# A change to a kernel

A Trainium2 kernel in raw Bass. Each change is traced through the code before it is run; then its result is given, and at the end why.

## The inputs

From the reference program:

~~~python
D_MODEL = 1024
BATCH = 1
SEQ = 128
DEPTH = 2
DEC_BATCH = 1
DEC_SEQ = 1024
PAST_LEN = 128
GRID_W = 64
N_MIXERS = 2
EXPAND = 2
D_INNER = EXPAND * D_MODEL
N_HEADS = 8
HEAD_DIM = D_INNER // (2 * N_HEADS)
V_DIM = 2 * HEAD_DIM
AXIS_DIM = HEAD_DIM // 2
ROPE_BASE = 10000.0
N_FOURIER_GROUPS = 8
FOURIER_GROUP_DIM = D_INNER // N_FOURIER_GROUPS
N_FOURIER_LAYERS = (DEPTH + 1) // 2
N_ATTN_LAYERS = DEPTH // 2
Q_BLOCK = 128
EPS = 1e-6
LAMBDA_STD = 0.1
kernel_name = 'hybrid_fnet_diffattn_dit_step'
_drawn_inputs = setup_inputs
def setup_inputs(seed: int = 0) -> dict:
    key = jax.random.key(seed)
    ks = jax.random.split(key, 19)
    nrm = jax.random.normal
    f32 = jnp.float32
    return {
        'x_prompt': nrm(ks[0], (BATCH, SEQ, D_MODEL), f32),
        'x_sample': nrm(ks[1], (DEC_BATCH, DEC_SEQ, D_MODEL), f32),
        'cache_k': nrm(ks[2], (DEC_BATCH, N_ATTN_LAYERS, PAST_LEN, N_HEADS, 2 * HEAD_DIM), f32),
        'cache_v': nrm(ks[3], (DEC_BATCH, N_ATTN_LAYERS, PAST_LEN, N_HEADS, V_DIM), f32),
        'c': nrm(ks[4], (DEC_BATCH, D_MODEL), f32),
        'c_ctx': nrm(ks[5], (D_MODEL,), f32),
        'norm_g': 1.0 + 0.01 * nrm(ks[6], (DEPTH, D_MODEL), f32),
        'w_ada': 0.5 * D_MODEL ** -0.5 * nrm(ks[7], (DEPTH, D_MODEL, 3 * D_MODEL), f32),
        'b_ada': 0.01 * nrm(ks[8], (DEPTH, 3 * D_MODEL), f32),
        'w_in_fourier': D_MODEL ** -0.5 * nrm(ks[9], (N_FOURIER_LAYERS, D_MODEL, 2 * D_INNER), f32),
        'w_out_fourier': D_INNER ** -0.5 * nrm(ks[10], (N_FOURIER_LAYERS, D_INNER, D_MODEL), f32),
        'w_in_attn': D_MODEL ** -0.5 * nrm(ks[11], (N_ATTN_LAYERS, D_MODEL, 4 * D_INNER), f32),
        'w_out_attn': D_INNER ** -0.5 * nrm(ks[12], (N_ATTN_LAYERS, D_INNER, D_MODEL), f32),
        'lam_q1': LAMBDA_STD * nrm(ks[13], (N_ATTN_LAYERS, HEAD_DIM), f32),
        'lam_k1': LAMBDA_STD * nrm(ks[14], (N_ATTN_LAYERS, HEAD_DIM), f32),
        'lam_q2': LAMBDA_STD * nrm(ks[15], (N_ATTN_LAYERS, HEAD_DIM), f32),
        'lam_k2': LAMBDA_STD * nrm(ks[16], (N_ATTN_LAYERS, HEAD_DIM), f32),
        'subln_g': 1.0 + 0.01 * nrm(ks[17], (N_ATTN_LAYERS, V_DIM), f32),
        'final_norm_g': 1.0 + 0.01 * nrm(ks[18], (D_MODEL,), f32),
    }
def setup_inputs(seed=0):
    import zlib
    import numpy as np
    out = dict(_drawn_inputs(seed))
    spreads = {}
    factors = {'cache_k': 7.531,
     'cache_v': 6.55,
     'norm_g': 5.907,
     'b_ada': 4.032,
     'lam_q1': 64.0,
     'lam_k1': 64.0,
     'lam_q2': 7.231,
     'lam_k2': 7.907,
     'subln_g': 63.831,
     'final_norm_g': 32.638}
    for name, (base, spread) in spreads.items():
        noise = np.random.default_rng([zlib.crc32(name.encode()), seed]).standard_normal(out[name].shape)
        drawn = base * np.exp(spread * noise) if base else spread * noise
        out[name] = __import__('jax').numpy.asarray(drawn.astype(out[name].dtype))
    for name, factor in factors.items():
        out[name] = (out[name] * factor).astype(out[name].dtype)
    return out
~~~

## The kernel

This version passes the check below. Parts that the changes do not touch are left out, as marked.

~~~python
import math
from contextlib import ExitStack
import numpy as np
import concourse.bass as bass
from concourse import mybir
F32 = mybir.dt.float32
F32R = mybir.dt.float32r
ALU = mybir.AluOpType
ACT = mybir.ActivationFunctionType
AX = mybir.AxisListType
P = 128
D = 1024
DT = D // P
NS = 1024
NP = 128
T = NS + NP
CH = 384
NCH = T // CH
TT = T // P
H = 8
E = 2048
ET = E // P
UC = 256
# ... lines 24 to 29 left out
SPEC = 580
# ... lines 31 to 35 left out
BANK = 512
# ... lines 37 to 50 left out
class InverseRms:
    def __init__(self, sh, sem, ps, name, first, stop, sum_bank, banks):
        self.sh, self.ps, self.first, self.stop, self.sum_bank, self.banks = sh, ps, first, stop, sum_bank, banks
        self.summed, self.rooted, self.inverted, self.spread, self.done = (
            sem(f"{name}_rms_{n}") for n in ("summed", "rooted", "inverted", "spread", "done"))
# ... lines 56 to 73 left out
    def copies(self, act):
        for k, bank in enumerate(self.banks):
            c = self.first // NCH + k
            act.wait_ge(self.spread, k + 1)
            act.copy(self.sh.ss[:, c * CH:(c + 1) * CH], self.ps[:, bank, 0:CH]).then_inc(self.done, 1)
# ... lines 79 to 81 left out
class HeadTiles:
    def __init__(self, nc, sh, q_d, k_d, past_k, v_d, past_v, g_d, y_d):
# ... lines 84 to 86 left out
        for s in range(2):
            for what, size, into in (("q", NS, self.q), ("k", KEYS, self.k)):
                pair = []
# ... lines 90 to 100 left out
        for part in range(2):
# ... lines 102 to 106 left out
        for part in range(2):
# ... lines 108 to 110 left out
class ProjectTiles:
# ... lines 112 to 138 left out
    def load_x(self, eng, x_src, c):
        tok = slice(c * CH, (c + 1) * CH)
        into = self.x_late[:, :, :] if c == NCH - 1 else self.x[:, :, tok]
        eng.dma_start(into, x_src.rearrange("d p t -> p d t")[:, :, tok]).then_inc(self.x_in[c], 16)
# ... lines 143 to 146 left out
    def split_hi(self, act, n, b, s=0, rows=slice(0, DT)):
        cols = slice(b * P, (b + 1) * P)
        act.wait_ge(self.raw_in[n % 2], 16 * (n // 2) + 16)
        act.copy(self.w[s][0][:, rows, cols], self.raw(n)[:, rows, cols]).then_inc(self.w_hi_done, 1)
# ... lines 151 to 190 left out
def modulated_gate(nc, sh, fold, x_in, cond, w_ada, b_ada, norm_g, lam_in, subln, final_g, ident, w_src, g_d, w_u):
    with ExitStack() as ctx:
        def at(name, shape, offset, dt=F32):
            return nc.alloc_sbuf_tensor_at(f"g_{name}", shape, dt, offset=sh.base + offset)
        def sem(name):
            return sh.own(nc.alloc_semaphore(f"g_{name}"))
# ... lines 197 to 214 left out
        ps = ctx.enter_context(nc.psum_tensor("g_ps", [P, 8, BANK], F32))
# ... lines 216 to 229 left out
        rms_summed, rms_rooted, rms_inverted, rms_spread, rms_done = (
            sem(f"rms_{n}") for n in ("summed", "rooted", "inverted", "spread", "done"))
# ... lines 232 to 263 left out
        def _(sp):
            sp.dma_start(cnd[:], cond).then_inc(cond_in, 16)
            sp.dma_start(wada0[:, 0, :], w_ada[0, 0][:, 0:2 * D]).then_inc(wada0_in[0], 16)
            sp.dma_start(x[:, 0, 0:T], x_in[0]).then_inc(x_tile_in[0], 16)
# ... lines 268 to 270 left out
            for k in range(1, DT):
                sp.dma_start(wada0[:, k, :], w_ada[0, k][:, 0:2 * D]).then_inc(wada0_in[k], 16)
                sp.dma_start(x[:, k, 0:T], x_in[k]).then_inc(x_tile_in[k], 16)
# ... lines 274 to 301 left out
        def _(pe):
# ... lines 303 to 319 left out
            for j in range(2 * DT):
                if j * P % BANK == 0:
                    pe.wait_ge(row_out, j * P // BANK + 1)
# ... lines 323 to 371 left out
        def _(act):
            act.wait_ge(cond_in, 16)
            act.activation(sh.cond[:], cnd[:], ACT.Silu).then_inc(silu_done, 1)
            for k in range(DT):
# ... lines 376 to 378 left out
                act.activation(sq[:, k % 2, :], x[:, k, 0:T], ACT.Square).then_inc(sq_done, 1)
            act.wait_ge(lam_mm, 1)
            act.activation(elam[:, :], ps[:, LAM, 0:2], ACT.Exp).then_inc(lam_exp, 1)
            def split_hi(n):
# ... lines 383 to 385 left out
                act.copy(w_hi[:, n % 2].rearrange("p d c -> p (d c)"), w_raw[:, n % 2, :]).then_inc(hi_ready[n % 2], 1)
# ... lines 387 to 390 left out
            for c in range(NCH):
                act.wait_ge(rms_spread, c + 1)
                act.copy(sh.ss[:, c * CH:(c + 1) * CH], ps[:, SPREAD[c], 0:CH]).then_inc(rms_done, 1)
# ... lines 394 to 415 left out
        def _(dve):
            dve.wait_ge(small_in, 16 * 6)
            dve.tensor_tensor(lam2[:, :], lam4[:, 0:4:2], lam4[:, 1:4:2], ALU.mult).then_inc(lam_prod, 1)
            dve.tensor_scalar(sh.subln[:, :], sh.subln[:, :], 1.0 - LAM_INIT, None, ALU.mult).then_inc(subln_done, 1)
# ... lines 420 to 427 left out
            for q in range(NQ):
                dve.tensor_copy(rows[:, q * BANK:(q + 1) * BANK], ps[0:2, q, :]).then_inc(row_out, 1)
# ... lines 430 to 442 left out
            dve.scalar_tensor_tensor(sc, sc, 1.0, sh.norm_g[:, 0], ALU.add, ALU.mult).then_inc(mod_ready, 1)
# ... lines 444 to 487 left out
            def step(op):
                steps[0] += 1
                op.then_inc(fold_step, 1)
            def settle():
                dve.wait_ge(fold_step, steps[0])
# ... lines 493 to 535 left out
            dve.scalar_tensor_tensor(scale, scale, 1.0, sh.norm_g[:, 1], ALU.add, ALU.mult).then_inc(modulated, 1)
# ... lines 537 to 540 left out
def project(nc, sh, tiles, x_src, x_stored, rope, out, kept_d, past, ahead, heads):
    LAYER = 1
    ROPE, GATE = 2 * H, H
    UNITS = ROPE + GATE
# ... lines 545 to 560 left out
    with ExitStack() as ctx:
        def at(name, shape, offset, dt=F32):
            return nc.alloc_sbuf_tensor_at(f"p1_{name}", shape, dt, offset=sh.base + offset)
        def sem(name):
            return sh.own(nc.alloc_semaphore(f"p1_{name}"))
# ... lines 566 to 569 left out
        turned = at("turned", [P, 2, T], 67584)
# ... lines 571 to 591 left out
        ps = ctx.enter_context(nc.psum_tensor("p1_ps", [P, 8, BANK], F32))
# ... lines 593 to 625 left out
        own_scored, own_maxed, own_expd, own_inverted, own_weighed, own_combined, own_turned = (
            sem(f"own_{n}") for n in ("scored", "maxed", "expd", "inverted", "weighed", "combined", "turned"))
# ... lines 628 to 633 left out
        def near(n):
# ... lines 635 to 640 left out
        def _(sp):
# ... lines 642 to 647 left out
            def store_turned(n):
                name = "qk"[n // H]
                for b in range(2):
                    sp.wait_ge(cut_hi_done, 2 * n + b + 1)
                    for c in range(2):
                        rows = slice(64 * c, 64 * c + 64)
                        sp.dma_start(out[f"{name}_hi"][n % H, c, b], cut_hi[rows, b, :].bitcast(F32)).then_inc(hi_stored, 16)
                        if name == "k":
                            sp.dma_start(out["new_k"][n % H, c, b], made_x[n % 2][rows, b, NS:T]).then_inc(k_stored[n % 2], 16)
# ... lines 657 to 680 left out
            def load_own_keys(n):
                s = n % 2
                for own, src in zip(own_qk, (heads.q_d, heads.k_d)):
                    for tile, part in zip(own, src):
                        sp.dma_start(tile[:, s].bitcast(F32), part[n].rearrange("c p t -> p c t")[:, :, NS:T]).then_inc(own_keys_in[s], 16)
            def load_own_gate(n):
                sp.dma_start(own_g[:, n % 2], heads.g_d[n][:, :, NS:T]).then_inc(own_in[n % 2], 16)
            def store_own(n):
                sp.wait_ge(own_gated, n + 1)
                sp.dma_start(heads.y_d[n][:, :, NS:T], own_y[:, n % 2]).then_inc(own_out[n % 2], 16)
# ... lines 691 to 707 left out
            sp.wait_ge(proj_done, made(UNITS - 1, "near_far"))
# ... lines 709 to 712 left out
            for j in range(H):
# ... lines 714 to 732 left out
                for x, into in ((v_hi, v_out[0]), (v_lo, v_out[1])):
                    sp.dma_start(into[:, 0:VA - 1], x[:, 0:VA - 1].bitcast(F32)).then_inc(v_stored[0], 16)
                    sp.dma_start(into[:, TT - 1], x[:, TT - 1].bitcast(F32)).then_inc(v_stored[0], 16)
# ... lines 736 to 743 left out
                for x, into in ((v_hi, v_out[0]), (v_lo, v_out[1])):
                    sp.dma_start(into[:, VA - 1:TT - 1], x[:, VA - 1:TT - 1].bitcast(F32)).then_inc(v_stored[1], 16)
# ... lines 746 to 749 left out
        def _(pe):
# ... lines 751 to 807 left out
            def values(j):
                p, i = j % 2, j // 2
                w_hi, w_lo = tiles.w[p]
                if j == 0:
                    pe.wait_ge(w_lo_done, v_ready(0) - 1)
                    pe.wait_ge(evicted, moved(UNITS - 1, "near_near"))
                    pe.wait_ge(combined, summed(UNITS - 1, "near_far"))
                else:
                    pe.wait_ge(w_lo_done, v_ready(j))
                if j == 1:
                    pe.wait_ge(evicted, moved(UNITS - 1, "late1"))
# ... lines 819 to 868 left out
        def _(act):
            def mixed_hi(m):
                if m in (0, 3):
                    act.copy(t_hi[m][:], t_sum[m]).then_inc(t_hi_done, 1)
# ... lines 873 to 879 left out
            def sums_hi(n, pair):
                act.wait_ge(s_summed, 4 * (n - 1) + (2, 4)[pair])
                both = slice(2 * pair, 2 * pair + 2)
                act.copy(s_hi[:, both], s_sum[:, both]).then_inc(s_hi_done, 1)
            def turned_hi(n, b):
# ... lines 885 to 889 left out
                act.copy(cut_hi[:, b, :], made_x[n % 2][:, b, :]).then_inc(cut_hi_done, 1)
            def past_split(c):
# ... lines 892 to 897 left out
                act.copy(past_hi[:, :], past_raw[:, :]).then_inc(past_hi_done, 1)
# ... lines 899 to 909 left out
            def unload(b):
# ... lines 911 to 914 left out
                act.copy(made_x[0][:, b, chunk(2)], ps[:, LATE[b], 0:CH]).then_inc(evicted, 1)
# ... lines 916 to 923 left out
            for n in range(1, UNITS):
# ... lines 925 to 937 left out
                act.copy(near(n)[:, chunk(0)], ps[:, Z1, 0:CH]).then_inc(snapped, 1)
                act.wait_ge(proj_done, made(n, "near_near"))
                act.wait_ge(combined, summed(n, "second"))
                act.activation(near(n)[:, chunk(0)], ps[:, Z1, 0:CH], func).then_inc(evicted, 1)
                act.wait_ge(proj_done, made(n, "fifth"))
                act.copy(far(n)[:, chunk(1)], ps[:, Z3, 0:CH]).then_inc(snapped, 1)
# ... lines 944 to 950 left out
                if n >= ROPE:
                    act.wait_ge(combined, summed(n, "near_far"))
                    act.activation(near(n)[:, chunk(1)], near(n)[:, chunk(1)], ACT.Silu).then_inc(lit, 1)
# ... lines 954 to 958 left out
                act.activation(near(n)[:, chunk(2)], ps[:, LATE[0], 0:CH], func).then_inc(evicted, 1)
# ... lines 960 to 965 left out
            def own_attention(n, at):
# ... lines 967 to 974 left out
                if at == 5:
                    act.wait_ge(own_turned, n + 1)
                    act.copy(own_at_hi[:, :], ps[:, TURN, 0:P]).then_inc(own_hi, 1)
# ... lines 978 to 990 left out
            for j in range(H):
                p = j % 2
                def next_hi():
# ... lines 994 to 1000 left out
                    act.copy(tiles.w[1 - p][0][:].rearrange("p d c -> p (d c)"), tiles.w_raw[:, n % 2, :]).then_inc(w_hi_done, 1)
                for at, t in enumerate(ORDER):
# ... lines 1003 to 1011 left out
                    act.copy(v_hi[:, t, :], ps[:, 4 * p + at % 3, 0:UC]).then_inc(v_hi_done, 1)
                    own_attention(j, at)
        @block.vector
        def _(dve):
            inverse_rms.invert(dve)
            dve.tensor_tensor(d_shift[:, :], sh.mod[:, LAYER, 4:8, 0], sh.mod[:, LAYER, 0:4, 0], ALU.subtract).then_inc(shift_done, 1)
            def norm(d):
                if d == 0:
                    dve.wait_ge(inverse_rms.done, 1)
                    dve.wait_ge(x_in[NCH - 1], 16)
                for tok, which in PIECES:
                    x = tiles.x_late[:, d, tok]
                    op = dve.scalar_tensor_tensor(x, x, sh.mod[:, LAYER, DT + d, which:which + 1],
                                                  sh.ss[:, 2 * CH + tok.start:2 * CH + tok.stop], ALU.mult, ALU.mult)
# ... lines 1026 to 1056 left out
            def sums_lo(n, pair):
                dve.wait_ge(s_summed, 4 * n)
                dve.wait_ge(s_hi_done, s_ready(n, pair))
                both = slice(2 * pair, 2 * pair + 2)
                dve.tensor_tensor(s_lo[:, both], s_sum[:, both], s_hi[:, both].bitcast(F32), ALU.subtract).then_inc(s_lo_done, 1)
            def add(n, event, into, bank, to, ready):
                dve.wait_ge(proj_done, made(n, ready))
                dve.tensor_tensor(into, ps[:, bank, 0:CH], to, ALU.add).then_inc(combined, 1)
            def sine(n):
# ... lines 1066 to 1073 left out
                dve.scalar_tensor_tensor(turned[:, :, 0:NS], made_x[n % 2][:, :, 0:NS], SCALE if n < H else 1.0,
                                         cs[:, 1:2, 0:NS].to_broadcast([P, 2, NS]), ALU.mult, ALU.mult).then_inc(sined, 1)
            def cosine(n):
                dve.wait_ge(sined, n + 1)
                dve.scalar_tensor_tensor(made_x[n % 2][:], made_x[n % 2][:], SCALE if n < H else 1.0,
                                         cs[:, 0:1, :].to_broadcast([P, 2, T]), ALU.mult, ALU.mult).then_inc(cosined, 1)
            def rotate(n):
                dve.wait_ge(cosined, n + 1)
                for b in range(2):
                    x = made_x[n % 2][:, b, 0:NS]
                    dve.tensor_tensor(x, x, turned[:, 1 - b, 0:NS], ALU.add if b else ALU.subtract).then_inc(rotated, 1)
# ... lines 1085 to 1089 left out
            def scale(n):
                for b in range(2):
# ... lines 1092 to 1094 left out
                    dve.tensor_scalar(x, x, out["scale"][:, b:b + 1], None, ALU.mult).then_inc(scaled, 1)
# ... lines 1096 to 1114 left out
            for n in range(1, UNITS):
# ... lines 1116 to 1119 left out
                add(n, "second", near(n)[:, chunk(1)], Z2, near(n)[:, chunk(0)], "sixth")
# ... lines 1121 to 1125 left out
                add(n, "third", far(n)[:, chunk(0)], Z4, near(n)[:, chunk(1)], "seventh")
# ... lines 1127 to 1134 left out
                add(n, "far_near", far(n)[:, chunk(0)], Z4, near(n)[:, chunk(1)], "far_near")
# ... lines 1136 to 1140 left out
                add(n, "near_far", near(n)[:, chunk(1)], Z3, near(n)[:, chunk(1)], "near_far")
                if n + 1 < UNITS:
# ... lines 1143 to 1145 left out
                if n + 1 < UNITS:
                    sums_lo(n + 1, 1)
            for half in range(2):
                tiles.split_lo(dve, UNITS, 1, v_ready(0) - 1 + half, rows=slice(4 * half, 4 * half + 4))
            scale(UNITS - 1)
            def own_attention(n, at):
# ... lines 1152 to 1156 left out
                if at == 3:
# ... lines 1158 to 1160 left out
                    dve.tensor_scalar(own_ratio[:, :], own_lsum[:, 0:1], own_linv[:, 1:2], sh.neg_lam[:, 0:1],
                                      ALU.mult, ALU.mult).then_inc(own_weighed, 1)
                    dve.wait_ge(own_weighed, n + 1)
                    dve.scalar_tensor_tensor(own_e[:, 0, :], own_e[:, 1, :], own_ratio[:, 0:1], own_e[:, 0, :],
                                             ALU.mult, ALU.add).then_inc(own_combined, 1)
# ... lines 1166 to 1169 left out
                if at == 6:
                    dve.wait_ge(own_rooted, n + 1)
                    dve.tensor_tensor(own_ofac[:, :], own_orstd[:, :], own_linv[:, 0:1], ALU.mult).then_inc(own_factor, 1)
                if at == 8:
# ... lines 1174 to 1177 left out
                    dve.tensor_tensor(own_y[:, s], ps[:, SCORE, UC:2 * UC].rearrange("p (a b) -> p a b", a=2), own_g[:, s],
                                      ALU.mult).then_inc(own_gated, 1)
            for j in range(H):
                p = j % 2
                def next_lo():
                    n = UNITS + j + 1
# ... lines 1184 to 1193 left out
def fourier_mix(nc, sh, fold, w_u, w_ny, g_d, y_d, dft_tok, dft_chan, ahead):
    with ExitStack() as ctx:
# ... lines 1196 to 1204 left out
        def sem(name):
            return sh.own(nc.alloc_semaphore(f"f_{name}"))
# ... lines 1207 to 1219 left out
        for q in range(2):
            for name, into in (("u_hi", u_hi), ("u_lo", u_lo)):
                tile, offset = own(f"{name}{q}", [P, 2, TILE5, QUAD], F32R)
                into.append(tile)
# ... lines 1224 to 1231 left out
        def aliased(name, shape, dt=F32):
            offset = (late[0] + 31) // 32 * 32
            late[0] = offset + size(shape)
            return at(name, shape, dt, offset)
        tok_raw = aliased("tok_raw", [P, TOKC])
        chan_raw = aliased("chan_raw", [P, CHANC])
        tok_hi = aliased("tok_hi", [P, TOKC], F32R)
        tok_lo = aliased("tok_lo", [P, TOKC], F32R)
        chan_hi = aliased("chan_hi", [P, 4, P], F32R)
        chan_lo = aliased("chan_lo", [P, 4, P], F32R)
        late[0] = hp_at
        ab_hi = aliased("ab_hi", [P, 2, 2, SPEC], F32R)
# ... lines 1244 to 1249 stand in the diff
        ps = ctx.enter_context(nc.psum_tensor("f_ps", [P, 8, BANK], F32))
        raw_in = [sh.own(semaphore) for semaphore in fold.raw_in]
        ny_in = sem("ny_in")
        tok_in, chan_in = sem("tok_in"), sem("chan_in")
        zeroed = sem("zeroed")
        gate_step = sem("gate_step")
        fold_hi = sem("fold_hi")
        fold_lo = sem("fold_lo")
        w_summed = sem("w_summed")
        w_hi_done = sem("w_hi_done")
# ... lines 1260 to 1263 left out
        bank_lo = sem("bank_lo")
        ny_split = sem("ny_split")
        ny_done = sem("ny_done")
        ny_copied = sem("ny_copied")
        ny_turned = sem("ny_turned")
        const_hi = sem("const_hi")
        const_lo = sem("const_lo")
        tok_done = sem("tok_done")
        spec_hi = sem("spec_hi")
        spec_lo = sem("spec_lo")
# ... lines 1274 to 1279 stand in the diff
        sh.heads_stored = [(semaphore, 16 * H // 2) for semaphore in y_out]
        for semaphore in fold.stored:
            sh.own(semaphore)
        BLOCKS = [(0, 0), (0, 1), (1, 1), (1, 0)]
        CHUNKS = len(BLOCKS) * DT
        BANKS = len(BLOCKS) * TILE5
        NY = BANKS % 8
        NY_HALVES = (slice(0, 288), slice(288, SLOTS))
        def token_tile(t):
            return slice(t * P, min((t + 1) * P, SLOTS))
        def rows(t):
            return P if t < 4 else REST
        EVEN, REST_AT = 258, 258
        cols = {}
        start = 0
        for name, width in (("e0", EVEN), ("e1", EVEN), ("e4", 324), ("e2", 256), ("e3", 256),
                            ("o0", EVEN), ("o1", EVEN), ("o4", 66), ("o2", 256), ("o3", 256)):
            cols[name] = slice(start, start + width)
            start += width
# ... lines 1299 to 1305 left out
        PIECES = [("A", 0), ("A", 1), ("B", 0), ("B", 1)]
        UNITS = [0, H] + list(range(1, H))
        first_piece = {}
        count = 0
        for n in UNITS:
            first_piece[n] = count
            count += 2 if n == H else 4
        def pieces(n):
            return PIECES[:2] if n == H else PIECES
        def spectrum_at(part):
            return (slice(0, 324), slice(324, SPEC))[part]
        def width(what, part):
            return 324 if part == 0 else 256
        @block.sync
        def _(sp):
# ... lines 1321 to 1331 left out
            def load_row(n):
                s = n % 2
                for tile, row in ((ab_hi, an_hi), (ab_lo, an_lo)):
# ... lines 1335 to 1338 left out
            for s in range(2):
                sp.dma_start(g[:, s], g_d[s]).then_inc(g_in[s], 16)
            sp.wait_ge(spec_lo, first_piece[H] + 2)
            for n in range(2):
                load_row(n)
            sp.dma_start(g[:, 2], g_d[2]).then_inc(g_in[2], 16)
            for n in range(H):
                s = n % 2
                if n + 2 < H:
                    sp.wait_ge(chan_done, n + 1)
                    load_row(n + 2)
                if n == H - 2:
                    sp.wait_ge(tok_done, first_piece[H - 1] + 4)
                    ahead(sp)
                sp.wait_ge(gated, n + 1)
                sp.dma_start(y_d[n], y[:, s]).then_inc(y_out[s], 16)
                if n + 3 < H:
                    sp.dma_start(g[:, n % 3], g_d[n + 3]).then_inc(g_in[n % 3], 16)
        @block.tensor
        def _(pe):
# ... lines 1359 to 1392 left out
            def tokens(n):
                q, at_col = n // 4, (n % 4) * P
                for k, (what, part) in enumerate(pieces(n)):
                    piece = first_piece[n] + k
                    if piece >= 3:
                        pe.wait_ge(spec_lo, piece - 2)
                    kind = "eo"[what == "B"]
                    order = [f"{kind}0", f"{kind}1", f"{kind}4"] if part == 0 else [f"{kind}2", f"{kind}3"]
                    for m, name in enumerate(order):
# ... lines 1402 to 1404 left out
                        else:
                            hi, lo = (x[q][0:rows(t), what == "B", t, at_col:at_col + P] for x in (u_hi, u_lo))
                        wide = cols[name].stop - cols[name].start
                        into = slice(REST_AT, REST_AT + wide) if name == "o4" else slice(0, wide)
                        for p, (a, x) in enumerate(passes(hi, lo, tok_hi[0:rows(t), cols[name]], tok_lo[0:rows(t), cols[name]])):
                            mm = pe.matmul(ps[:, piece % 3, into], a, x, start=(m == 0 and p == 0),
                                           stop=(m == len(order) - 1 and p == 2), skip_group_check=True)
                    mm.then_inc(tok_done, 1)
            def spectra(n):
                s = n % 2
                pe.wait_ge(spec_lo, first_piece[n] + 4)
                pe.wait_ge(row_in[s], 32 * (n // 2) + 32)
                if n >= 2:
                    pe.wait_ge(gated, n - 1)
# ... lines 1419 to 1423 left out
                for near in range(2):
                    bank = 3 + 2 * s + near
                    for m in range(2):
                        for p, (a, tile) in enumerate(passes(chan_hi[:, near + 2 * m, :], chan_lo[:, near + 2 * m, :], ab_hi, ab_lo)):
                            for half, x in enumerate(moving(tile, m, near)):
# ... lines 1429 to 1431 left out
                if n >= 1:
                    pe.wait_ge(ctx_gated, n)
                for near in range(2):
                    for m in range(2):
                        for p, (a, tile) in enumerate(passes(chan_hi[:, near + 2 * m, :], chan_lo[:, near + 2 * m, :], ab_hi, ab_lo)):
                            mm = pe.matmul(ps[:, 7, 68 * near:68 * near + 68], a, tile[:, s, m, 256:324],
                                           start=(m == 0 and p == 0), stop=(m == 1 and p == 2), skip_group_check=True)
                mm.then_inc(chan_done, 1)
            tokens(0)
            turn_ny()
            pe.wait_ge(bank_lo, BANKS + 1)
            tokens(H)
            tokens(1)
            for n in range(H):
                spectra(n)
                if n + 2 < H:
                    tokens(n + 2)
        @block.gpsimd
# ... lines 1450 to 1455 stand in the diff
                act.wait_ge(w_summed, j + 1)
                if j >= 3:
                    wait_chunk(act, j - 3)
                act.copy(w_hi[:, j % 3, :], w_sum[:, j % 2, :]).then_inc(w_hi_done, 1)
            def rows_hi(k):
                h_hi = (hp_hi, hm_hi)[k // DT]
                act.copy(h_hi[:, k % DT, :], fold.rows(k)).then_inc(fold_hi, 1)
            def drain(bank):
                b, t = bank // TILE5, bank % TILE5
                q, odd = BLOCKS[b]
                act.wait_ge(bank_done, bank + 1)
                act.copy(u_hi[q][0:rows(t), odd, t, :], ps[0:rows(t), bank % 8, :]).then_inc(bank_hi, 1)
# ... lines 1468 to 1472 left out
            act.copy(ny_hi[:].rearrange("p d g -> p (d g)"), ny_raw[:, :]).then_inc(ny_split, 1)
# ... lines 1474 to 1488 left out
            act.copy(tok_hi[:, :], tok_raw[:, :]).then_inc(const_hi, 1)
            act.wait_ge(chan_in, 16)
            act.copy(chan_hi[:].rearrange("p a b -> p (a b)"), chan_raw[:, :]).then_inc(const_hi, 1)
            for t in range(TILE5):
                drain(TILE5 * 3 + t)
            act.wait_ge(ny_done, 1)
            for half, part in enumerate(NY_HALVES):
                act.copy(ny_rows[:, part], ps[0:H, NY + half, 0:part.stop - part.start]).then_inc(ny_copied, 1)
            def ny_hi_half():
                act.wait_ge(ny_turned, 1)
                act.wait_ge(zeroed, 2)
# ... lines 1500 to 1528 stand in the diff
                    dve.wait_ge(w_lo_done, j - 1)
                odd = BLOCKS[j // DT][1]
                dve.tensor_tensor(w_sum[:, j % 2, :], w_raw[:, j % 3, 0, :], w_raw[:, j % 3, 1, :],
                                  ALU.subtract if odd else ALU.add).then_inc(w_summed, 1)
            def weights_lo(j):
                dve.wait_ge(w_hi_done, j + 1)
                dve.tensor_tensor(w_lo[:, j % 3, :], w_sum[:, j % 2, :], w_hi[:, j % 3, :].bitcast(F32),
                                  ALU.subtract).then_inc(w_lo_done, 1)
            def rows_lo(k):
                h_hi, h_lo = ((hp_hi, hp_lo), (hm_hi, hm_lo))[k // DT]
# ... lines 1539 to 1582 left out
            def spectrum_lo(n, k):
                what, part = pieces(n)[k]
                piece = first_piece[n] + k
                dve.wait_ge(spec_hi, piece + 1)
                span, wide = spectrum_at(part), width(what, part)
                if n == H:
                    into, hi, held = an_lo[0:H, span], an_hi[0:H, span], H
                else:
                    held = P - (what == "B")
                    into, hi = (x[0:held, n % 2, int(what == "B"), span] for x in (ab_lo, ab_hi))
                dve.tensor_tensor(into, ps[0:held, piece % 3, 0:wide], hi.bitcast(F32), ALU.subtract).then_inc(spec_lo, 1)
            def gate(n):
                s = n % 2
                f, fc = ps[:, 3 + 2 * s:5 + 2 * s, :].rearrange("p a b -> p (a b)"), ps[:, 7, :]
                ya, yb, ga, gb = y[:, s, 0, :], y[:, s, 1, :], g[:, n % 3, 0, :], g[:, n % 3, 1, :]
                def pair(x, begin, step, take):
                    return x[:, begin:begin + 2 * step].rearrange("p (a b) -> p a b", b=step)[:, :, take]
                def turned(x, begin, step, take):
                    return x[:, begin:begin + 2 * step].rearrange("p (a b) -> p a b", b=step)[:, ::-1, take]
                dve.wait_ge(chan_done, n + 1)
# ... lines 1603 to 1634 stand in the diff
                for k in range(len(pieces(n))):
                    spectrum_lo(n, k)
                if n == 0:
                    ny_lo_half()
            for n in range(H):
                gate(n)
def out_project(nc, sh, layer, y_src, w_src, x_src, x_dst, tiles, stored, y_out=None, following=None):
    with ExitStack() as ctx:
        def at(name, shape, offset, dt=F32):
            return nc.alloc_sbuf_tensor_at(f"o{layer}_{name}", shape, dt, offset=sh.base + offset)
        def sem(name):
            return sh.own(nc.alloc_semaphore(f"o{layer}_{name}"))
# ... lines 1647 to 1653 left out
        ps = ctx.enter_context(nc.psum_tensor(f"o{layer}_ps", [P, 8, BANK], F32))
# ... lines 1655 to 1680 left out
        place = {step: k for k, step in enumerate(order)}
        def chunk(c):
            return slice(c * CH, (c + 1) * CH)
# ... lines 1684 to 1746 left out
        def _(pe):
# ... lines 1748 to 1764 left out
            for d in range(DT):
                pe.wait_ge(x_done, DT * (LAST - 1) + d + 1)
                if d >= 5:
                    pe.wait_ge(early_rms.done, 2)
# ... lines 1769 to 1789 left out
        def _(act):
            def w_hi(e):
                act.wait_ge(w_in[e % 2], 16 * (e // 2 + 1))
                act.copy(w[:, :, 0, e, :], w_raw[:, e % 2, :].rearrange("p (d c) -> p d c", c=P)).then_inc(w_hi_done, 1)
            def y_hi_half(c, e):
# ... lines 1795 to 1798 left out
                act.copy(y_hi[:, e, :], y_raw[:, k % NR, :]).then_inc(y_hi_done, 1)
# ... lines 1800 to 1840 left out
        def _(dve):
# ... lines 1842 to 1849 left out
            def evict(c, d):
# ... lines 1851 to 1853 left out
                for m, tok in enumerate((slice(0, min(CH, cut)), slice(min(CH, cut), CH))):
                    if tok.stop > tok.start:
                        op = dve.scalar_tensor_tensor(x[d][:, tok], ps[:, d, tok], sh.mod[:, layer, 2 * DT + d, m:m + 1], x[d][:, tok],
                                                      ALU.mult, ALU.add)
# ... lines 1858 to 1865 left out
            def normalise(tile, d, factor):
                dve.scalar_tensor_tensor(tile, tile, sh.final_g[:, d:d + 1], factor, ALU.mult, ALU.mult).then_inc(normed, 1)
# ... lines 1868 to 1887 left out
            def next_norm(c):
                dve.wait_ge(early_rms.done, c + 1)
                dve.wait_ge(following.x_in[c], 16)
                for d in range(DT):
                    x_next = following.normed(c, d)
                    dve.scalar_tensor_tensor(x_next, x_next, sh.mod[:, layer + 1, DT + d, 0:1], sh.ss[:, chunk(c)],
                                             ALU.mult, ALU.mult).then_inc(following.t_done, 1)
# ... lines 1895 to 1900 left out
            def mix(block):
                near, far = [block(k, 0) for k in range(2)], [block(k, 1) for k in range(2)]
                dve.wait_ge(following.h_lo_done, LAST * DT)
                dve.tensor_tensor(near[0], far[0], near[0], ALU.subtract).then_inc(following.t_summed, 1)
# ... lines 1905 to 1907 left out
                dve.tensor_tensor(far[1], far[1], near[0], ALU.subtract).then_inc(following.t_summed, 1)
                dve.wait_ge(following.t_summed, 3)
                dve.tensor_tensor(near[1], near[1], far[1], ALU.subtract).then_inc(following.t_summed, 1)
            for d in range(DT):
# ... lines 1912 to 1927 left out
                if y_out is not None and 3 <= d < DT - 1:
                    for k in range(4 * (d - 3), 4 * (d - 2)):
                        c, m = k // DT, k % DT
                        if m == 0:
                            dve.wait_ge(again_in[c], 16)
                            dve.wait_ge(early_rms.done, c + 1)
# ... lines 1934 to 1939 left out
def attention(nc, sh, keys_in, g_d, y_d, ahead):
    with ExitStack() as ctx:
        def sb(name, shape, dt=F32):
            return ctx.enter_context(nc.sbuf_tensor(f"a_{name}", shape, dt))
        def sem(name):
            return sh.own(nc.alloc_semaphore(f"a_{name}"))
# ... lines 1946 to 1956 left out
        ps = ctx.enter_context(nc.psum_tensor("a_ps", [P, 8, BANK], F32))
        TURN, OB = 6, 7
        qk_in = [[sh.own(semaphore) for semaphore in pair] for pair in keys_in.arrived]
        v_in = [sh.own(semaphore) for semaphore in keys_in.v_arrived]
        g_in = [sem(f"g_in{s}") for s in range(2)]
# ... lines 1962 to 1970 left out
        turned = sem("turned")
# ... lines 1972 to 1980 left out
        gated = sem("gated")
# ... lines 1982 to 1989 left out
        def step(i, m, last):
            if m < 0 or (last and m >= STEPS):
                return None
            return i + m // STEPS, m % STEPS
        block = ctx.enter_context(nc.Block())
        @block.sync
        def _(sp):
            def load_g(n, s):
                sp.dma_start(g[:, s], g_d[n][:, :, 0:NS]).then_inc(g_in[s], 16)
            def store(n, s):
                sp.wait_ge(gated, QT * n + QT + 1)
# ... lines 2001 to 2022 left out
        def _(pe):
# ... lines 2024 to 2041 left out
            def rotate(pair, m_, last):
                def turn(at_step, n):
# ... lines 2044 to 2051 left out
                    mm.then_inc(turned, 1)
                def apply(at_step, n):
# ... lines 2054 to 2057 left out
                    if n == 0:
                        if m % QT == 0:
                            pe.wait_ge(v_in[s], 64 * i + 64)
                        pe.wait_ge(gated, STEPS * i + m + 1)
# ... lines 2062 to 2092 left out
        def _(act):
            act.sem_inc(expd, 2)
            act.sem_inc(gated, 1)
            act.sem_inc(at_lo_done, 1)
            act.preload_act_table_set("natural_log_exp_and_others")
            def rotate(pair, m_, last):
# ... lines 2099 to 2105 left out
                def high_half(at_step, n):
# ... lines 2107 to 2110 left out
                    act.wait_ge(turned, NG * (STEPS * i + m) + n + 1)
# ... lines 2112 to 2149 left out
        def _(dve):
            def rotate(pair, m_, last):
# ... lines 2152 to 2157 left out
                def low_half(at_step, n):
# ... lines 2159 to 2163 left out
                    into = at_lo[:, tiles[0]:tiles[-1] + 1, :].rearrange("p a b -> p (a b)")
                    hi = at_hi[:, tiles[0]:tiles[-1] + 1, :].rearrange("p a b -> p (a b)").bitcast(F32)
                    dve.tensor_tensor(into, ps[:, TURN, 0:len(tiles) * P], hi, ALU.subtract).then_inc(at_lo_done, 1)
                def weigh(at_step):
# ... lines 2168 to 2174 left out
                    dve.tensor_scalar(ratio[:, s:s + 1], lsum[:, s, 0:1], linv[:, s, 1:2], sh.neg_lam[:, 0:1],
                                      ALU.mult, ALU.mult).then_inc(ratio_done, 1)
                def combine(at_step):
# ... lines 2178 to 2182 left out
                    dve.scalar_tensor_tensor(e[:, s, 0, 0:KEYS], e[:, s, 1, 0:KEYS], ratio[:, s:s + 1],
                                             e[:, s, 0, 0:KEYS], ALU.mult, ALU.add).then_inc(combined, 1)
                def scale_factor(at_step):
# ... lines 2186 to 2190 left out
                    dve.tensor_tensor(ofac[:, s:s + 1], orstd[:, s:s + 1], linv[:, s, 0:1], ALU.mult).then_inc(factor, 1)
                def gate(at_step):
# ... lines 2193 to 2197 left out
                    if t == 0:
                        dve.wait_ge(g_in[s], 16 * i + 16)
                    gt = g[:, s, :, t * P:(t + 1) * P]
                    dve.tensor_tensor(gt, ps[:, OB, UC:2 * UC].rearrange("p (a b) -> p a b", a=2), gt,
                                      ALU.mult).then_inc(gated, 1)
# ... lines 2203 to 2299 left out
def tables():
# ... lines 2301 to 2330 left out
    near = np.concatenate([np.cos(angles(c, j, UC)), np.ones((1, P))])
# ... lines 2332 to 2346 left out
def layout(i):
# ... lines 2348 to 2356 left out
    both = lambda v: np.repeat(v[..., None], 2, axis=-1)
# ... lines 2358 to 2360 left out
    near, far = channel_pairs()
# ... lines 2362 to 2405 left out
~~~

## The check

Each version is built for the chip and then run in the instruction-level simulator with its race detector on. The run must end, and the outputs must be finite and agree with the reference within bounds. A version can fail by a data race, a semaphore race, a deadlock, NaN or inf, wrong values, a read of memory that it has not written, or a refusal by the build. The simulator fills memory that was never written with NaN and refuses most reads of bytes that still belong to an earlier tile.

## Change 1, to the kernel above

~~~diff
--- before.py
+++ after.py
@@ -1244,6 +1244,7 @@
         ab_lo = aliased("ab_lo", [P, 2, 2, SPEC], F32R)
         an_hi = aliased("an_hi", [P, SPEC], F32R)
         an_lo = aliased("an_lo", [P, SPEC], F32R)
+        first_rows = aliased("first_rows", [1, 2 * BANK + 136])
         late[0] = sh.base + 30720
         y = aliased("y", [P, 2, 2, T])
         g = aliased("g", [P, 3, 2, T])
@@ -1274,6 +1275,7 @@
         row_in = [sem(f"row_in{s}") for s in range(2)]
         chan_done = sem("chan_done")
         ctx_gated = sem("ctx_gated")
+        rows_out = sem("rows_out")
         gated = sem("gated")
         g_in = [sem(f"g_in{s}") for s in range(3)]
         y_out = [nc.alloc_semaphore(f"f_y_out{s}") for s in range(2)]
@@ -1450,6 +1452,25 @@
         def _(pool):
             pool.memset(un_hi[:].bitcast(F32), 0.0).then_inc(zeroed, 1)
             pool.memset(un_lo[:].bitcast(F32), 0.0).then_inc(zeroed, 1)
+            def gate_rows(n):
+                s = n % 2
+                f, fc = first_rows[:, 0:2 * BANK], first_rows[:, 2 * BANK:2 * BANK + 136]
+                ya, yb, ga, gb = y[0:1, s, 0, :], y[0:1, s, 1, :], g[0:1, n % 3, 0, :], g[0:1, n % 3, 1, :]
+                pool.wait_ge(g_in[n % 3], 16 * (n // 3) + 16)
+                pool.wait_ge(rows_out, 3 * n + 1)
+                pool.wait_ge(gate_step, 7 * n + 5)
+                pool.tensor_tensor(ya[:, NS + 64:T], fc[:, 3:67], ga[:, NS + 64:T], ALU.mult)
+                pool.tensor_tensor(yb[:, NS + 64:T], fc[:, 71:135], gb[:, NS + 64:T], ALU.mult)
+                pool.tensor_tensor(yb[:, NS:NS + 1], fc[:, 70:71], gb[:, NS:NS + 1], ALU.mult)
+                pool.tensor_tensor(ya[:, 767:768], fc[:, 0:1], ga[:, 767:768], ALU.mult)
+                pool.tensor_tensor(yb[:, 0:1], fc[:, 69:70], gb[:, 0:1], ALU.mult).then_inc(ctx_gated, 1)
+                pool.wait_ge(rows_out, 3 * n + 3)
+                pool.wait_ge(gate_step, 7 * n + 7)
+                pool.tensor_tensor(ya[:, 512:767], f[:, 1:256], ga[:, 512:767], ALU.mult)
+                pool.tensor_tensor(ya[:, 768:NS], f[:, 256:512], ga[:, 768:NS], ALU.mult)
+                pool.tensor_tensor(yb[:, 512:NS], f[:, 512:NS], gb[:, 512:NS], ALU.mult).then_inc(gated, 1)
+            for n in range(H):
+                gate_rows(n)
         @block.scalar
         def _(act):
             def weights_hi(j):
@@ -1500,29 +1521,38 @@
                 ny_bank = ps[:, NY + 2, 0:TILE5 * H].rearrange("p (t g) -> p t g", g=H)
                 act.copy(un_hi[:, 0:4, 0:H], ny_bank[:, 0:4, :])
                 act.copy(un_hi[0:REST, 4, 0:H], ny_bank[0:REST, 4, :]).then_inc(bank_hi, 1)
-            def spectrum_hi(n):
-                for k, (what, part) in enumerate(pieces(n)):
-                    piece = first_piece[n] + k
-                    act.wait_ge(tok_done, piece + 1)
-                    span, wide = spectrum_at(part), width(what, part)
-                    if n == H:
-                        into, held = an_hi[0:H, span], H
-                    else:
-                        held = P - (what == "B")
-                        into = ab_hi[0:held, n % 2, int(what == "B"), span]
-                    act.copy(into, ps[0:held, piece % 3, 0:wide]).then_inc(spec_hi, 1)
-            for n in UNITS:
-                spectrum_hi(n)
+            def spectrum_hi(n, k):
+                what, part = pieces(n)[k]
+                piece = first_piece[n] + k
+                act.wait_ge(tok_done, piece + 1)
+                span, wide = spectrum_at(part), width(what, part)
+                if n == H:
+                    into, held = an_hi[0:H, span], H
+                else:
+                    held = P - (what == "B")
+                    into = ab_hi[0:held, n % 2, int(what == "B"), span]
+                act.copy(into, ps[0:held, piece % 3, 0:wide]).then_inc(spec_hi, 1)
+            for n in UNITS[:3]:
+                for k in range(len(pieces(n))):
+                    spectrum_hi(n, k)
                 if n == 0:
                     ny_hi_half()
+            for n in range(H):
+                act.wait_ge(chan_done, n + 1)
+                if n >= 1:
+                    act.wait_ge(ctx_gated, n)
+                act.copy(first_rows[:, 2 * BANK:2 * BANK + 136], ps[0:1, 7, 0:136]).then_inc(rows_out, 1)
+                for near in range(2):
+                    if n + 2 < H:
+                        spectrum_hi(n + 2, near)
+                    if n >= 1:
+                        act.wait_ge(gated, n)
+                    act.copy(first_rows[:, near * BANK:(near + 1) * BANK], ps[0:1, 3 + 2 * (n % 2) + near, :]).then_inc(rows_out, 1)
+                for k in range(2, 4):
+                    if n + 2 < H:
+                        spectrum_hi(n + 2, k)
         @block.vector
         def _(dve):
-            done = [0]
-            def step(op):
-                done[0] += 1
-                op.then_inc(gate_step, 1)
-            def settle():
-                dve.wait_ge(gate_step, done[0])
             def weights_sum(j):
                 dve.wait_ge(raw_in[j % 3], 16 * (j // 3) + 16)
                 if j >= 2:
@@ -1603,32 +1633,22 @@
                 dve.wait_ge(g_in[n % 3], 16 * (n // 3) + 16)
                 if n >= 2:
                     dve.wait_ge(y_out[s], 16 * (n // 2))
-                step(dve.tensor_tensor(ya[:, 0:NS], f, ga[:, 0:NS], ALU.mult))
-                step(dve.tensor_tensor(yb[:, 0:768:767], f[:, 0:768:767], gb[:, 0:768:767], ALU.mult))
+                dve.tensor_tensor(ya[:, 0:NS], f, ga[:, 0:NS], ALU.mult).then_inc(gate_step, 1)
+                dve.tensor_tensor(yb[:, 0:768:767], f[:, 0:768:767], gb[:, 0:768:767], ALU.mult).then_inc(gate_step, 1)
                 if n + 2 < H:
                     spectrum_lo(n + 2, 0)
-                step(dve.tensor_tensor(pair(ya, NS, 64, slice(0, 64)), pair(fc, 2, 69, slice(0, 64)), pair(ga, NS, 64, slice(0, 64)), ALU.mult))
-                step(dve.tensor_tensor(pair(yb, NS + 1, 63, slice(0, 63)), turned(fc, 3, 68, slice(0, 63)),
-                                  pair(gb, NS + 1, 63, slice(0, 63)), ALU.mult))
-                step(dve.tensor_tensor(yb[:, NS:T:127], fc[:, 2:135:132], gb[:, NS:T:127], ALU.mult))
-                settle()
-                dve.tensor_tensor(ya[0:1, NS + 64:T], fc[0:1, 3:67], ga[0:1, NS + 64:T], ALU.mult)
-                dve.tensor_tensor(yb[0:1, NS + 64:T], fc[0:1, 71:135], gb[0:1, NS + 64:T], ALU.mult)
-                dve.tensor_tensor(yb[0:1, NS:NS + 1], fc[0:1, 70:71], gb[0:1, NS:NS + 1], ALU.mult)
-                dve.tensor_tensor(ya[0:1, 767:768], fc[0:1, 0:1], ga[0:1, 767:768], ALU.mult)
-                dve.tensor_tensor(yb[0:1, 0:1], fc[0:1, 69:70], gb[0:1, 0:1], ALU.mult).then_inc(ctx_gated, 1)
+                dve.tensor_tensor(pair(ya, NS, 64, slice(0, 64)), pair(fc, 2, 69, slice(0, 64)), pair(ga, NS, 64, slice(0, 64)), ALU.mult).then_inc(gate_step, 1)
+                dve.tensor_tensor(pair(yb, NS + 1, 63, slice(0, 63)), turned(fc, 3, 68, slice(0, 63)),
+                                  pair(gb, NS + 1, 63, slice(0, 63)), ALU.mult).then_inc(gate_step, 1)
+                dve.tensor_tensor(yb[:, NS:T:127], fc[:, 2:135:132], gb[:, NS:T:127], ALU.mult).then_inc(gate_step, 1)
                 if n + 2 < H:
                     spectrum_lo(n + 2, 1)
-                step(dve.tensor_tensor(pair(yb, 1, 511, slice(0, 255)), turned(f, 1, 511, slice(0, 255)),
-                                  pair(gb, 1, 511, slice(0, 255)), ALU.mult))
-                step(dve.tensor_tensor(pair(yb, 0, 512, slice(256, 512)), turned(f, 0, 512, slice(256, 512)),
-                                  pair(gb, 0, 512, slice(256, 512)), ALU.mult))
+                dve.tensor_tensor(pair(yb, 1, 511, slice(0, 255)), turned(f, 1, 511, slice(0, 255)),
+                                  pair(gb, 1, 511, slice(0, 255)), ALU.mult).then_inc(gate_step, 1)
+                dve.tensor_tensor(pair(yb, 0, 512, slice(256, 512)), turned(f, 0, 512, slice(256, 512)),
+                                  pair(gb, 0, 512, slice(256, 512)), ALU.mult).then_inc(gate_step, 1)
                 if n + 2 < H:
                     spectrum_lo(n + 2, 2)
-                settle()
-                dve.tensor_tensor(ya[0:1, 512:767], f[0:1, 1:256], ga[0:1, 512:767], ALU.mult)
-                dve.tensor_tensor(ya[0:1, 768:NS], f[0:1, 256:512], ga[0:1, 768:NS], ALU.mult)
-                dve.tensor_tensor(yb[0:1, 512:NS], f[0:1, 512:NS], gb[0:1, 512:NS], ALU.mult).then_inc(gated, 1)
                 if n + 2 < H:
                     spectrum_lo(n + 2, 3)
             for n in UNITS[:3]:
~~~

### Trace

1. Hunks in order.
 - `first_rows`: new SBUF tile [1, 1160] fp32, 4640 bytes, placed after `an_lo`.
 - `rows_out`: new semaphore.
 - Pool gains `gate_rows(n)`: eight products on partition 0 of `y`, raising `ctx_gated` and `gated`.
 - ACT: `spectrum_hi(n, k)` is split per piece. `UNITS[:3]` comes first, then a loop over eight heads that copies row 0 of PSUM bank 7 and banks 3..6 into `first_rows`.
 - DVE: `step`/`settle` and the eight row-0 products go; seven ops per head raise `gate_step` directly.

2. Space. From `late[0] = hp_at`, `ab_hi` and `ab_lo` take 2·2·580·4 = 9280 bytes each, and `an_hi` and `an_lo` 2320 each, 23200 in all. `first_rows` ends at 27840. `y` restarts at `sh.base + 30720`, so it does not follow `first_rows`. Where `hp_at` lies, and where `ahead(sp)` loads, are in lines left out. The growth is small. The first write to `first_rows` follows `chan_done` 1, which comes after PE's last bank matmuls, so old readers of the fold tiles are behind it.

3. Does every byte of `first_rows` get written before Pool reads it? The context copy fills 1024:1160 from `ps[0:1, 7, 0:136]`; PE writes two spans of 68, exactly 136. Each `near` copy fills 512 columns. Pool reads f 1:256, 256:512 and 512:1024 after `rows_out` 3n+3, and fc 0..134 after 3n+1. ACT raises three per head: head 0 gives 1, 2, 3; head 4 gives 13, 14, 15; head 7 gives 22, 23, 24. Only ACT increments, so the counts are unambiguous. Closed.

4. Can ACT overwrite `first_rows` while Pool still reads? The context part of head n waits `ctx_gated` n, raised by Pool's fifth product of head n-1. The f part waits `gated` n, raised by its last product. All five (or three) products use partition 0, hence one Q7 core, which takes them in order. The stale-read warning of the Trainium skill's GPSIMD page concerns a different core's partitions, so it does not apply here. No open WAR remains.

5. Pool against DVE on `y`. DVE raises 7 per head: `ya` 0:1024; `yb` 0 and 767; the context pair; the turned context pair; the two ends; then two far pairs. Pool's first half waits 7n+5 (5, 33, 54 for heads 0, 4, 7), the second 7n+7 (7, 35, 56). The first half overwrites `ya` 1088:1152 and 767, and `yb` 1088:1152, 1024 and 0, all written by steps 1 to 5. DVE steps 6 and 7 may run alongside; they write `yb` 1..255, 512..766, then 256..511, 768..1023. Neither contains 0 or anything from 1024 up, and neither touches `ya`. The second half follows step 7. Disjoint or ordered.

6. Does removing `settle()` expose DVE to itself? The remaining seven outputs are mutually disjoint, and `spectrum_lo` writes `ab_lo`/`an_lo`. No later DVE op reads `y`. The waits are replaced by those on Pool.

7. Releases. PE's `spectra(n)` waits `gated` n-1 before reusing banks 3+2s; that value means Pool saw both ACT copies (3(n-2)+3) and all DVE reads (7(n-2)+7) of head n-2. Bank 7 reuse waits `ctx_gated` n, which covers ACT's copy and DVE's steps 3 to 5 of head n-1. The store of `y` and the reload of `g[:, n % 3]` follow `gated` n+1, covering DVE and Pool alike. Pool also waits `g_in` for its own slot. DVE's rewrite of `y` at n≥2 waits `y_out` 16·(n//2). Nothing is freed early.

8. Deadlock, head 0. `first_piece`: 0→0, H→4, 1→6, 2→10. After `chan_done` 1 ACT copies the context, then piece 10 needs `tok_done` 11. PE's `tokens(2)` needs `spec_lo` 8 for piece 10 and 9 for piece 11; unit 1 supplies up to 10. Piece 12 needs 10 and piece 13 needs 11, the latter from DVE's `spectrum_lo(2, 0)`, which follows piece 10's `spec_hi`. No cycle.

9. Head 4: ACT's near-0 copy waits `gated` 4, from head 3's Pool work, needing `rows_out` 12 and `gate_step` 28; step 28 precedes DVE's `spectrum_lo(5, 2)`. PE's `spectra(4)` needs `ctx_gated` 4, which needs `gate_step` 26 and `rows_out` 10, both before it. In heads 6 and 7 ACT skips the spectrum pieces and, after `chan_done` n+1, waits only on earlier heads. `spec_hi` order stays 0..9, then 10, 11, 12, 13, matching DVE. Closed.

10. Slots of `ab`: `spectrum_hi(n + 2, k)` writes parity n%2 after `chan_done` n+1, so after PE's last read by `spectra(n)`. `ny_hi_half()` still follows unit 0.

11. PSUM banks between ACT and DVE. After `chan_done` n+1, does ACT's row-0 copy read a bank that DVE reads in the same quadrant? For heads 0 to 5, bank 7 is ordered: ACT's context copy precedes `spec_hi` for piece 0, on which DVE waits before its fc ops. For banks 3+2s and 4+2s nothing orders ACT's copies against DVE's reads, and in heads 6 and 7 bank 7 is open too. These are reads only. The Trainium skill's PSUM page says two engines reading one bank × quadrant at once also raise a collision on silicon. In a race between memory accesses, however, two reads change nothing; PE's writes are ordered by step 7. Whether the simulator's detector counts read against read cannot be seen in the printed lines, so this remains the residual risk.

12. Operands. Pool reads and writes only SBUF, all partition 0, equal widths: 64/64, 1/1, 255/255, 256/256, 512/512. ACT reads PSUM fp32 and writes SBUF fp32. The removed DVE operands map one to one: f[0:1, 1:256] becomes first_rows 1:256, and fc[70:71] keeps its index. The values are the same.

13. Weighing: values, counts, releases and progress close. The riskiest new access is ACT's copy into `first_rows` while Pool uses it, closed by `act.wait_ge(gated, n)` and `act.wait_ge(ctx_gated, n)`. The unordered ACT/DVE reads of one bank are the one doubt, along with the unseen placement. The forecast is a pass, with a bank conflict the likeliest failure.

Verdict before the run: it passes the check (chance of passing: 72 in 100).

### Result

The version failed with a data race.

~~~text
PsumBankConflict: PSUM bank conflict (core 0): Activation READ(f_ps) and the earlier DVE READ(f_ps) both use PSUM bank 3, partitions 0-31, and nothing orders them: the earlier instruction is DVE instruction #388 and engine Activation is only synchronized with DVE instructions through #384.
Prior Instruction I-4238 : DVE TensorTensor out=[dt.float32@f_y_2251_set+1152:[[4608, 128], [767, 2]]] in=[dt.float32@f_ps_set+1536:[[4096, 128], [767, 2]], dt.float32@f_g_2252_set+1152:[[6912, 128], [767, 2]]] op=AluOpType.mult  update:S[f_gate_step]++1
Current Instruction I-3877 : ACT TensorCopy out=[dt.float32@f_first_rows_2250_set:[[1160, 1], [1, 512]]] in=[dt.float32@f_ps_set+1536:[[4096, 1], [1, 512]]]  update:S[f_rows_out]++1
~~~

## Trying a fix

Step 11 found it: nothing orders ACT's bank 3 copy into `first_rows` behind DVE #388, the product at columns 0 and 767, since ACT knows DVE only through #384. ACT's copies must follow `gate_step` 7n+7, and for bank 7, open in heads 6 and 7, 7n+5.

~~~diff
--- before.py
+++ after.py
@@ -1540,12 +1540,16 @@
             for n in range(H):
                 act.wait_ge(chan_done, n + 1)
+                if n + 2 < H:
+                    spectrum_hi(n + 2, 0)
                 if n >= 1:
                     act.wait_ge(ctx_gated, n)
+                act.wait_ge(gate_step, 7 * n + 5)
                 act.copy(first_rows[:, 2 * BANK:2 * BANK + 136], ps[0:1, 7, 0:136]).then_inc(rows_out, 1)
+                if n + 2 < H:
+                    spectrum_hi(n + 2, 1)
+                if n >= 1:
+                    act.wait_ge(gated, n)
+                act.wait_ge(gate_step, 7 * n + 7)
                 for near in range(2):
-                    if n + 2 < H:
-                        spectrum_hi(n + 2, near)
-                    if n >= 1:
-                        act.wait_ge(gated, n)
                     act.copy(first_rows[:, near * BANK:(near + 1) * BANK], ps[0:1, 3 + 2 * (n % 2) + near, :]).then_inc(rows_out, 1)
                 for k in range(2, 4):
~~~

Each ACT copy now follows every DVE read of its bank for that head. Later DVE reads stand behind PE's rewrite, which waits for Pool. The new risk is a cycle: DVE needs piece 0 before step 3 and piece 1 before step 6, so ACT splits those pieces before the waits for 7n+5 and 7n+7; pieces 2 and 3 follow. No cycle remains. The unseen placement of `first_rows` against the loads of `ahead(sp)` is the main doubt. Chance of passing: 84 in 100.

The patched version passed the check.

The pass confirms that ordering the readers clears the conflict in every head, without the doubted placement of `first_rows` causing a failure. The patched version was not run on a chip. It is a cure, though "must follow" is too strong for 7n+7 and for 7n+5: the copies of `f` could wait for 7n+2, with DVE's far pairs waiting for them through `rows_out`, and DVE's bank 7 products could likewise wait for the context copy. It gives up the overlap of ACT's copies with the gate products, and makes Pool's two `gate_step` waits redundant. No run tested the bank 7 wait alone.

## Why change 1 failed

Two engines may not be in one PSUM bank × 32-partition quadrant at once, reads against reads included; the rule stands in the Trainium skill's PSUM page and in the message. Before the change DVE made the row-0 products itself, so after `chan_done` its queue alone read the gate's banks. The page measured ScalarE-read with VectorE-read raising the error, mostly with wrong data, so reads that overlap could return wrong data on a chip (not run).

The trace in hindsight. Step 11 cited the collision rule, then set it aside with "two reads change nothing". That leaned on the checker treating PSUM reads as plain memory accesses, which the step itself left open. Comparing `act.wait_ge(chan_done, n + 1)` with `dve.wait_ge(chan_done, n + 1)` showed both engines released by one event. Step 13 then called a closed access the riskiest and forecast a pass, though it named a bank conflict the likeliest failure. Step 2 left out the rounding to 32 bytes in `aliased`: at four bytes an element `first_rows` ends 27872 bytes after the start of `ab_hi`, not 27840, which did no harm, since the patched version keeps the same placement and passed.

Step 11 also overstated the gap. In heads 0 to 5 the near-0 copy comes before `spectrum_hi(n + 2, 1)`, for which DVE waits before its far pairs, so only DVE's first two products were open against that copy. Its second doubt, bank 7 in heads 6 and 7, was sound (no run showed it); the patched version closes it with `act.wait_ge(gate_step, 7 * n + 5)`.

To carry over. When a change lets an engine (TensorE, ACT or DVE) access a PSUM bank that another engine also accesses, look for a wait ordering each pair of accesses in that bank × 32-partition quadrant, read against read included. A shared wait on the producing matmul does not order two readers of its result.
